# A change to a kernel

A Trainium2 kernel in raw Bass. Each change is traced through the code before it is run; then its result is given, and at the end why.

## The inputs

From the reference program:

~~~python
D_MODEL = 1024
BATCH = 1
SEQ = 512
DEPTH = 2
GRID_W = 64
CTX_LEN = 256
HEAD_DIM = 64
NA_HEADS = 6
NA_DIM = NA_HEADS * HEAD_DIM
NA_ROWS = 8
NA_COLS = 16
NA_QBLOCK = 16
NA_KSPAN = 32
HG_HEADS = 6
HG_DK = 64
HG_DV = 64
HG_DIM = HG_HEADS * HG_DV
HG_CHUNK = 64
CONV_DIM = 256
CONV_WIDTH = 3
MIX_DIM = NA_DIM + HG_DIM + CONV_DIM
N_EXPERTS = 16
EXPERT_DIM = 512
EC_CAPACITY_FACTOR = 2
ROPE_BASE = 10000.0
NORM_EPS = 1e-6
N_MOD = 6
N_A_LAYERS = DEPTH // 2
N_B_LAYERS = DEPTH - N_A_LAYERS
A_HEADS = D_MODEL // (2 * HEAD_DIM)
A_VDIM = 2 * HEAD_DIM
A_QK_WIDTH = A_HEADS * 2 * HEAD_DIM
A_V_WIDTH = A_HEADS * A_VDIM
B_HEADS = D_MODEL // HEAD_DIM
B_WIDTH = B_HEADS * HEAD_DIM
FFN_HIDDEN = 256 * ((8 * D_MODEL // 3 + 255) // 256)
BLOCK_Q = 128
NUM_BUCKETS = 32
MAX_DISTANCE = 128
N_MOD_2 = 9
EPS = 1e-6
_drawn_inputs = setup_inputs
def setup_inputs(seed=0):
    out = dict(first_inputs(seed))
    for name, value in second_inputs(seed + 1).items():
        if name != "x":
            out[name + "_2"] = value
    return out
def setup_inputs(seed=0):
    import zlib
    import numpy as np
    out = dict(_drawn_inputs(seed))
    spreads = {}
    factors = {'na_q_norm': 8.0,
     'na_k_norm': 8.0,
     'na_rpb': 6.395,
     'hg_norm': 3.269,
     'norm_g_2': 7.381,
     'a_lambda_2': 37.638,
     'a_subln_g_2': 25.517,
     'kv_ada_b_2': 7.976,
     'kv_norm_g_2': 8.0,
     'final_g_2': 8.079}
    for name, (base, spread) in spreads.items():
        noise = np.random.default_rng([zlib.crc32(name.encode()), seed]).standard_normal(out[name].shape)
        drawn = base * np.exp(spread * noise) if base else spread * noise
        out[name] = jnp.asarray(drawn.astype(out[name].dtype))
    for name, factor in factors.items():
        out[name] = (out[name] * factor).astype(out[name].dtype)
    return out
~~~

## The kernel

This version passes the check below. Parts that the changes do not touch are left out, as marked.

~~~python
from contextlib import ExitStack
import numpy as np
import concourse.bass as bass
from concourse import mybir
F32 = mybir.dt.float32
I32 = mybir.dt.int32
U32 = mybir.dt.uint32
F32R = mybir.dt.float32r
ALU = mybir.AluOpType
ACT = mybir.ActivationFunctionType
AX = mybir.AxisListType.X
P = 128
D = 1024
KT = D // P
NLAT, NCTX = 512, 256
NTOK = NLAT + NCTX
# ... lines 17 to 30 left out
FT = FFN // P
FT_TILES = -(-FT // KT)
# ... lines 33 to 37 left out
TILE = KT * P
# ... lines 39 to 46 left out
N_PT = len(PT)
# ... lines 48 to 50 left out
    at, col = {}, 0
# ... lines 52 to 56 left out
        at[name] = col
# ... lines 58 to 61 left out
    at, col = {}, 0
    for name, n in [("ident", P), ("ones", P), ("blk", P), ("rot", P), ("iota", NLAT), ("ctx0", 1), ("win", 64),
                    ("causal", P), ("masks", 4 * P), ("eps", 1)]:
        at[name] = col
# ... lines 66 to 76 left out
    for dst in range(P):
        b, o = dst // 16 % 4, dst % 16
        base = dst - dst % DH
        src, sign = {0: (16 + o, -1.0), 1: (o, 1.0), 2: (48 + o, -1.0), 3: (32 + o, 1.0)}[b]
# ... lines 81 to 131 left out
FIRST = {}
_g = 0
for _name, _count in PLAN:
    FIRST[_name] = _g
# ... lines 136 to 141 left out
    def __init__(self, ctx, nc, name):
        self.sem = ctx.enter_context(nc.semaphore(name))
        self.count = 0
    def reserve(self, n):
        base = self.count
        self.count += n
        return base
def build(nc, wtile, wmod, conds, params, consts, rope, onehot, rpb, x_in, out, dbg=None, dbg_name="X", upto=99, limit=10 ** 9):
    with ExitStack() as ctx:
# ... lines 151 to 156 left out
        X = sb_split("X", KT * NTOK)
        H = sb_split("H", 8192)
        ring = sb_split("ring", SLOTS * TILE)
        PB = sb_split("PB", 23552)
# ... lines 161 to 164 left out
        mods, cur = (modc, modn), [0]
        coef = sb("coef", 64)
        spare = sb("spare", 2048)
# ... lines 168 to 171 left out
        rb, FROW = spare[:, 0:NTOK], spare[:, NTOK:NTOK + NLAT]
        X_R, H_R, ring_R, PB_R, small_R = (nc.alloc_sbuf_tensor_at(f"{name}_r", [P, n], F32R, offset=byte) for name, (byte, n) in at_byte.items())
        psum = ctx.enter_context(nc.psum_tensor("psum", [P, 8 * 512], F32))
        bank = [psum[:, 512 * i:512 * i + 512] for i in range(8)]
        rpb_rows = nc.dram_tensor("rpb_rows", (DEPTH * NA_HEADS, GRID_W, RPB_ROW), F32, kind="Internal").ap()
        rel_rows = nc.dram_tensor("rel_rows", (A_HEADS, P, REL_W), F32, kind="Internal").ap()
        x_save = nc.dram_tensor("x_save", (P, KT * NTOK), F32, kind="Internal").ap()
        kv_save = nc.dram_tensor("kv_save", (P, 8192), F32, kind="Internal").ap()
        cond_save = nc.dram_tensor("cond_save", (1, 3 * D), F32, kind="Internal").ap()
        h_rows = [nc.dram_tensor(f"h_rows_{l}", (NTOK, D), F32, kind="Internal").ap() for l in range(DEPTH)]
        fpos_save = nc.dram_tensor("fpos_save", (B_HEADS, NLAT), F32, kind="Internal").ap()
        sig = lambda name: Signal(ctx, nc, name)
        loaded = [ctx.enter_context(nc.semaphore(f"loaded{i}")) for i in range(SLOTS)]
        tile_used = ctx.enter_context(nc.semaphore("tile_used"))
# ... lines 186 to 188 left out
        act_freed, dve_freed = sig("act_freed"), sig("dve_freed")
        act_step, dve_step = sig("act_step"), sig("dve_step")
        part_ready, part_used = sig("part_ready"), sig("part_used")
        sums_ready = sig("sums_ready")
# ... lines 193 to 196 left out
        out_ready, out_copied = sig("out_ready"), sig("out_copied")
# ... lines 198 to 206 left out
        high_ready, low_ready = sig("high_ready"), sig("low_ready")
        x_saved, x_loaded = sig("x_saved"), sig("x_loaded")
        rope_loaded, bias_loaded = sig("rope_loaded"), sig("bias_loaded")
        mod_in = [sig(f"mod_in{b}") for b in range(4)]
# ... lines 211 to 217 stand in the diff
        prod_ready, hid_split = sig("prod_ready"), sig("hid_split")
        n_stream = min(N_TILES, limit)
        block = ctx.enter_context(nc.Block())
        Xv = X[:, :].rearrange("p (k t) -> p k t", k=KT)
        Hv = H[:, 0:KT * NTOK].rearrange("p (k t) -> p k t", k=KT)
        pt = lambda i, a=0, b=NTOK: PB[:, i * NTOK + a:i * NTOK + b]
        pr = lambda name, i=0, n=1: par[:, PCOL[name] + i:PCOL[name] + i + n]
        cn = lambda name, a, b: con[:, CCOL[name] + a:CCOL[name] + b]
        ident = cn("ident", 0, P)
        ones = cn("ones", 0, P)
# ... lines 228 to 230 left out
        mcol = lambda which, i: mods[cur[0]][:, 72 * which + i:72 * which + i + 1]
# ... lines 232 to 235 left out
        COND = [quarters(PB[:, N_PT * NTOK + i * D:N_PT * NTOK + (i + 1) * D]) for i in range(3)]
        MOD_WIN = [quarters(T[:, a:a + TILE]) for T, a in ((H, 6144), (H, 7168), (PB, 21504), (PB, 22528))]
        COND_FFN = Xv[:, 0:4, NLAT:NTOK]
        MOD_FFN = [quarters(spare[:, 0:TILE]), quarters(spare[:, TILE:2 * TILE]), Xv[:, 4:8, NLAT:NTOK]]
# ... lines 240 to 243 left out
        def stage(flowing=False, **programs):
# ... lines 245 to 260 left out
        V = lambda eng, ins: chain(eng, dve_step, ins)
        A = lambda eng, ins: chain(eng, act_step, ins)
# ... lines 263 to 285 left out
        def condition(eng, i, base, buf, into, crows, junk):
            if i >= 2:
                eng.wait_ge(mod_used.sem, base + i - 1)
            for w, crow in enumerate(crows):
                ins = nc.vector.scalar_tensor_tensor(buf if w == len(crows) - 1 else junk[i % 2], buf, 1.0, crow, ALU.mult, ALU.mult, accum_out=into(w))
            ins.then_inc(mod_used.sem, 1)
        def add_bias(eng, which, width, col, n, bias):
            for w in range(width):
                at = mods[which][:, 72 * w + col:72 * w + col + n]
# ... lines 295 to 303 stand in the diff
            def fetch(self, eng):
                nb = len(self.buffers)
                for i, (tile, which, col, width) in enumerate(self.jobs):
                    if i >= nb:
                        eng.wait_ge(mod_used.sem, self.b_used + i - nb + 1)
                    eng.dma_start(self.buffers[i % nb], quarters(wmod[tile])).then_inc(mod_in[i % nb].sem, 16)
            def apply(self, eng, step):
# ... lines 311 to 316 stand in the diff
            def finish(self, eng):
# ... lines 318 to 343 left out
            def ten(eng):
                eng.wait_ge(inputs_in.sem, n_in)
# ... lines 346 to 369 left out
        def token_parts(with_ctx):
            return [(0, NLAT, 0)] + ([(NLAT, NTOK, 1)] if with_ctx else [])
        part = lambda T, base, stride: (lambda k, a, b: T[:, base + k * stride + a:base + k * stride + b])
        WIDE = ((part(H, 0, NTOK), part(X, 0, NTOK)), (part(H_R, 0, NTOK), part(X_R, 0, NTOK)))
        SLIM = ((part(H, 0, NLAT), part(H, KT * NLAT, NLAT)), (part(H_R, 0, NLAT), part(H_R, KT * NLAT, NLAT)))
        MIXED = ((part(PB, 0, NTOK), part(PB, KT * NTOK, NTOK)), (part(PB_R, 0, NTOK), part(PB_R, KT * NTOK, NTOK)))
        def inverse_root(eng, sums, out, n):
            for dst, src in sums:
# ... lines 378 to 446 stand in the diff
                nc.vector.tensor_tensor(low(g0 + j), slot(g0 + j), high(j).bitcast(F32), ALU.subtract).then_inc(low_ready.sem, 1)
            def passes(eng, j):
                eng.wait_ge(high_ready.sem, hi0 + j + 1)
# ... lines 450 to 463 stand in the diff
                            eng.wait_ge(dve_freed.sem, fv + n_ctx[j - 1])
                    b = 2 * (j % 2)
# ... lines 466 to 473 stand in the diff
                                                          start=(not last and k == 0 and x == 0), stop=(last and k == KT - 1))
                    mm.then_inc(tile_used, 1)
            def sca(eng):
                for j in range(0 if weights else 2):
                    split_high(eng, j)
                for j in range(n):
                    if j + 2 < n:
                        split_high(eng, j + 2)
                    eng.wait_ge(tile_used, g0 + j + 1)
                    nc.scalar.activation(dest(j, 0), bank[2 * (j % 2)][:, 0:NLAT], ACT.Copy, scale=scale).then_inc(act_freed.sem, 1)
            def vec(eng):
                for j in range(0 if weights else 2):
                    split_low(eng, j)
                for j in range(n):
# ... lines 488 to 491 left out
                    if with_ctx[j]:
                        eng.wait_ge(tile_used, g0 + j + 1)
                        nc.vector.tensor_copy(dest(j, 1), bank[2 * (j % 2) + 1][:, 0:NCTX]).then_inc(dve_freed.sem, 1)
                if beside is not None:
                    beside[0].finish(eng)
# ... lines 497 to 510 stand in the diff
                for j in range(n):
                    c, q = divmod(j, 4)
                    for w_part, x_parts in passes(eng, j):
# ... lines 514 to 523 left out
            def sca(eng):
                for j in range(2):
                    split_high(eng, j)
                for j in range(n):
                    if j + 2 < n:
                        split_high(eng, j + 2)
                    if j % 4 == 3:
                        eng.wait_ge(tile_used, g0 + j + 1)
                        for t in range(n_tok):
                            nc.scalar.copy(dest(j // 4, t), bank[ob(j // 4, t)][:, 0:width]).then_inc(act_freed.sem, 1)
# ... lines 534 to 536 left out
            stage(tensor=ten, scalar=sca, vector=vec)
        def residual(name, src, gate, with_ctx, parts_at, loaded_x=None):
# ... lines 539 to 545 stand in the diff
                    if j >= 2:
                        eng.wait_ge(dve_freed.sem, fv + j - 1)
# ... lines 548 to 557 left out
            def sca(eng):
                split_high(eng, 0)
                split_high(eng, 1)
                for k in range(KT):
                    nc.scalar.copy(parts_at[1][0](k, 0, end), src[:, k, 0:end]).then_inc(sums_ready.sem, 1)
                for j in range(2, KT):
                    split_high(eng, j)
            def vec(eng):
# ... lines 566 to 572 left out
                for j in range(KT):
# ... lines 574 to 576 left out
                    for a, e, w in token_parts(with_ctx):
                        ins = nc.vector.scalar_tensor_tensor(Xv[:, j, a:e], bank[2 * (j % 2) + w][:, 0:e - a], gate(w, j),
# ... lines 579 to 584 stand in the diff
                for i in range(2):
# ... lines 586 to 616 left out
            def ten(eng):
                for i in range(n):
                    eng.wait_ge(part_ready.sem, squared + i + 1)
                    if i >= n_banks:
                        eng.wait_ge(part_used.sem, read + i - n_banks + 1)
                    for a, b, w in parts(i):
                        mm = nc.tensor.matmul(bank[n_banks * w + i % n_banks][:, 0:b - a], blk, work[i][:, a:b], start=True, stop=True)
                    mm.then_inc(sums_ready.sem, 1)
# ... lines 625 to 639 left out
            def ten(eng):
                for i in range(n):
                    nc.tensor.matmul(bank[i], cn("rot", 0, P), tiles[i], start=True, stop=True).then_inc(part_ready.sem, 1)
# ... lines 643 to 792 left out
            def sca(eng):
                for dst, src in pairs:
                    eng.dma_start(dst, src).then_inc(side_dma.sem, 16)
                eng.wait_ge(side_dma.sem, end)
# ... lines 797 to 799 left out
            def sca(eng):
                eng.dma_start(H[:, 0:2 * NLAT], rope).then_inc(rope_loaded.sem, 16)
                eng.wait_ge(rpb_spread.sem, 16 * DEPTH * NA_HEADS)
                for h in range(NA_HEADS):
                    for up in range(2):
                        off = (l * NA_HEADS + h) * GRID_W * RPB_ROW + RPB_PAD + (1 - up) * RPB_C + NA_COLS - 1
                        src = bass.AP(tensor=rpb_rows.tensor, offset=off, ap=[[RPB_ROW - 1, 64], [RPB_C, 14], [1, GRID_W]])
                        eng.dma_start(BT[64 * up:64 * up + 64, h, :, :], src).then_inc(bias_loaded.sem, 16)
# ... lines 808 to 1117 left out
        def experts(l, with_ctx):
# ... lines 1119 to 1146 left out
            g0 = FIRST[f"exp_{l}"]
            n_tiles = 12 * N_EXP
            AHEAD = 4
# ... lines 1150 to 1156 stand in the diff
            middle = lambda e: range(gate_tile(e) + 8, min(gate_tile(e) + 12, n_tiles))
            later = lambda e: range(gate_tile(e) + 12, min(gate_tile(e) + 16, n_tiles)) if e else range(0)
# ... lines 1159 to 1393 left out
            def poo(eng):
                for t in range(ntt):
                    eng.wait_ge(tok_copied.sem, b_tc + 2 * t + 2)
                    eng.dma_start(h_rows[l][t * P:(t + 1) * P, :], HT[:, t, :]).then_inc(tok_stored.sem, 16)
                eng.wait_ge(index_ready.sem, b_ix + 1)
                eng.wait_ge(tok_stored.sem, b_ts + 16 * ntt)
                for e in range(N_EXP):
                    if e >= 2:
                        eng.wait_ge(gath_ready.sem, b_ga + 2 * (e - 2) + 2)
# ... lines 1403 to 1431 stand in the diff
                        mm.then_inc(tile_used, 1)
                eng.wait_ge(hid_split.sem, b_hs + FT)
# ... lines 1434 to 1457 left out
            def vec(eng):
# ... lines 1459 to 1470 left out
                def out(j):
                    eng.wait_ge(tile_used, tile_out(j))
                    nc.vector.scalar_tensor_tensor(Xv[:, j, 0:NLAT], bank[4 + j % 2][:, :], coef[:, 16 + j:17 + j], Xv[:, j, 0:NLAT],
                                                   ALU.mult, ALU.add).then_inc(dve_freed.sem, 1)
# ... lines 1475 to 1479 left out
                for t in range(2, n_out):
                    split_low(eng, n_in + t)
                    if t % FT_TILES == 0:
# ... lines 1483 to 1491 stand in the diff
        S3 = [PB[:, 16384 + b * 2 * NLAT:16384 + (b + 1) * 2 * NLAT] for b in range(2)]
        ET3 = [PB[:, 18432 + b * 2 * NLAT:18432 + (b + 1) * 2 * NLAT] for b in range(2)]
        BT2 = PB[:, 20480:20480 + 2048].rearrange("p (h n) -> p h n", h=A_HEADS)
        OTOK = H[:, 0:4096].rearrange("p (j n) -> p j n", j=4)
        KV = PB[:, 11776:11776 + 8192]
        FPOS = PB[0:B_HEADS, 19968:19968 + NLAT]
        O4 = PB[:, 4096:8192].rearrange("p (k t) -> p k t", k=KT)
# ... lines 1499 to 1503 left out
        def differential(weights, normed):
# ... lines 1505 to 1541 left out
                    def out(eng, o, r, h=h, j=j):
                        dst = OTOK[:, j, h * P:(h + 1) * P]
                        nc.vector.tensor_scalar(r[:, 1:2], r[:, 1:2], tiny[:, 9:10], None, ALU.mult)
                        V(eng, nc.vector.tensor_scalar(dst, o[:, 0, :], r[:, 0:1], None, ALU.mult))
                        return nc.vector.scalar_tensor_tensor(dst, o[:, 1, :], r[:, 1:2], dst, ALU.mult, ALU.add)
# ... lines 1547 to 1582 left out
            def n4(eng):
                for h in range(A_HEADS):
# ... lines 1585 to 1594 stand in the diff
            t1_ = small[0:N_EXP, 0:512]
# ... lines 1596 to 1610 left out
                V(eng, nc.vector.tensor_tensor_scan(t2_, con[0:B_HEADS, CCOL["ones"]:CCOL["ones"] + 1].broadcast_to([B_HEADS, NLAT]), t1_, 0.0, ALU.mult, ALU.add))
# ... lines 1612 to 1614 left out
            def keep(eng):
                eng.dma_start(kv_save, KV).then_inc(kv_saved.sem, 16)
                eng.dma_start(fpos_save, FPOS).then_inc(kv_saved.sem, 16)
                eng.wait_ge(kv_saved.sem, end)
# ... lines 1619 to 1622 left out
            stage(scalar=keep)
        def forgetting(weights, normed):
            end = kv_loaded.reserve(32) + 32
            project("wq", 0, 8, SLIM, lambda j, w: QK2(j), no_ctx(8), scale=DH ** -0.5, weights=weights, normed=normed)
            ready, fa = part_ready.reserve(B_HEADS), act_freed.reserve(B_HEADS)
            freed = dve_freed.reserve(1)
            def bias_rows(eng):
                for h in range(B_HEADS):
                    if h >= 2:
                        eng.wait_ge(act_freed.sem, fa + h - 1)
                    nc.tensor.matmul(bank[h % 2], ident[:, h:h + 1].broadcast_to([P, P]), FROW[:, :], start=True, stop=True).then_inc(part_ready.sem, 1)
# ... lines 1634 to 1644 left out
            for pair in range(B_HEADS // 2):
                OTP = small[:, (pair % 2) * NLAT:(pair % 2 + 1) * NLAT]
                for j in range(4):
                    nk = (j + 1) * P
                    def pre(eng, S, bs, pair=pair, j=j, nk=nk):
                        for m in range(2):
                            h = 2 * pair + m
                            ins = nc.vector.scalar_tensor_tensor(S[:, m, :], FK[:, h, 0:nk], FQ[:, j, h:h + 1], bank[bs[m]][:, 0:nk], ALU.add, ALU.add)
# ... lines 1653 to 1655 left out
                    units.append(dict(
                        nk=nk, width=DH, pre=pre, pre_a=None, out=scale_rows(OTP[:, j * P:(j + 1) * P]),
                        qk=[(m, 0, nk, QK2(pair)[64 * m:64 * m + 64, j * P:(j + 1) * P], KV[64 * m:64 * m + 64, pair * NLAT:pair * NLAT + nk]) for m in range(2)],
# ... lines 1659 to 1681 stand in the diff
                    a, b = ((0, NLAT), (NLAT, NTOK))[w]
                    return pt(PT[cols[j]], a, b)
                return at
# ... lines 1685 to 1691 stand in the diff
                    weights=weights, normed=normed, beside=besides[l])
            project_rows(f"win_{l}", N_PT, 2, NA_DIM, WIDE, lambda c, t: (VN, VI)[c][:, t, :], TT)
# ... lines 1694 to 1701 left out
            back = x_loaded.reserve(16) + 16
            stage(scalar=lambda eng, l=l: eng.dma_start(X[:, :], x_save if l else x_in).then_inc(x_loaded.sem, 16))
# ... lines 1704 to 1752 stand in the diff
                eng.dma_start(dbg, env[dbg_name][:, 0:dbg.shape[1]]).then_inc(side_dma.sem, 16)
# ... lines 1754 to 1758 left out
        stage(scalar=store)
# ... lines 1760 to 1762 left out
def feature_tiles(w, cols=None):
# ... lines 1764 to 1779 left out
    ins = [np.concatenate([row_tiles(g), row_tiles(u)]) for g, u in zip(gate, up)]
    outs = [w.reshape(4, P, TILE) for w in down]
    order = [ins[0]]
# ... lines 1783 to 1802 left out
    fam["wo0"], fam["wq"], fam["wo1"] = (feature_tiles(a[n][0]) for n in ("a_w_o_2", "b_w_q_2", "b_w_o_2"))
# ... lines 1804 to 1835 left out
~~~

## The check

Each version is built for the chip and then run in the instruction-level simulator with its race detector on. The run must end, and the outputs must be finite and agree with the reference within bounds. A version can fail by a data race, a semaphore race, a deadlock, NaN or inf, wrong values, a read of memory that it has not written, or a refusal by the build. The simulator fills memory that was never written with NaN and refuses most reads of bytes that still belong to an earlier tile.

## Change 1, to the kernel above

~~~diff
--- before.py
+++ after.py
@@ -211,7 +211,8 @@
         mod_start = [sig(f"mod_start{b}") for b in range(N_MOD_START // 2)]
         mod_used, cond_loaded, cond_ready, cond_saved = sig("mod_used"), sig("cond_loaded"), sig("cond_ready"), sig("cond_saved")
         params_in, x_in_loaded, rpb_spread = sig("params_in"), sig("x_in_loaded"), sig("rpb_spread")
-        tile_normed = sig("tile_normed")
+        tile_normed, tile_high = sig("tile_normed"), sig("tile_high")
+        square_ready, square_added, squares_summed = sig("square_ready"), sig("square_added"), sig("squares_summed")
         norm_ready, root_ready = sig("norm_ready"), sig("root_ready")
         kv_saved, kv_loaded = sig("kv_saved"), sig("kv_loaded")
         expo_ready, decay_ready, cell_ready = sig("expo_ready"), sig("decay_ready"), sig("cell_ready")
@@ -295,9 +296,9 @@
                 ins = nc.vector.tensor_tensor(at, at, bias, ALU.add)
             V(eng, ins)
         class Modulation:
-            def __init__(self, runs, buffers, crows, steps):
+            def __init__(self, runs, buffers, crows, steps, ready=0):
                 self.jobs = [(MOD_FIRST[name] + i, which, col + i, width) for name, first, n, which, col, width in runs for i in range(first, first + n)]
-                self.buffers, self.crows, self.steps = buffers, crows, steps
+                self.buffers, self.crows, self.steps, self.ready = buffers, crows, steps, ready
                 n, nb = len(self.jobs), len(buffers)
                 self.base = [mod_in[b].reserve(16 * len(range(b, n, nb))) for b in range(nb)]
                 self.b_used = mod_used.reserve(n)
@@ -311,6 +312,8 @@
                 n, nb = len(self.jobs), len(self.buffers)
                 for i, (tile, which, col, width) in enumerate(self.jobs):
                     if i * self.steps // n == step:
+                        if i == 0 and self.ready:
+                            eng.wait_ge(cond_loaded.sem, self.ready)
                         eng.wait_ge(mod_in[i % nb].sem, self.base[i % nb] + 16 * (i // nb + 1))
                         crows = self.crows[0:2] if width == 2 else self.crows[-1:]
                         condition(eng, i, self.b_used, self.buffers[i % nb], lambda w: mod_col(which, w, col), crows, junk)
@@ -378,69 +381,144 @@
                 ins = nc.scalar.activation(dst, src, ACT.Ln, bias=cn("eps", 0, 1), scale=1.0 / n)
             A(eng, ins)
             return nc.scalar.activation(out, out, ACT.Exp, scale=-0.5)
-        def norm_modulate(weight, shift, scale, with_ctx, split=None, saved=None, weights=None, flowing=False):
+        LOG_EXP = "natural_log_exp_and_others"
+        class Squares:
+            def __init__(self, updated, with_ctx, buffers, banks=(6, 7), last=(1, 1), by_part=False, freed=None, moved=None):
+                self.updated, self.buffers, self.banks, self.freed, self.moved = updated, buffers, banks, freed, moved
+                self.parts = token_parts(with_ctx)
+                self.direct = [KT - last[w] for _, _, w in self.parts]
+                order = [(k, w) for w in range(len(self.parts)) for k in range(KT)] if by_part else [(k, w) for k in range(KT) for w in range(len(self.parts))]
+                self.order, self.place = order, {x: i for i, x in enumerate(order)}
+                self.adds = [(k, w) for k, w in order if 1 <= k < self.direct[w]]
+                self.added = {x: i for i, x in enumerate(self.adds)}
+                self.b_ready, self.b_added, self.b_sum = square_ready.reserve(len(order)), square_added.reserve(len(self.adds)), squares_summed.reserve(1)
+                self.total = [spare[:, 1280 + a:1280 + b] for a, b, w in self.parts]
+            def square(self, k, w):
+                return self.buffers[w][k % len(self.buffers[w])]
+            def sca(self, eng, before_last):
+                for k, w in self.order:
+                    a, b, _ = self.parts[w]
+                    nb = len(self.buffers[w])
+                    if (k, w) == (KT - 1, 0):
+                        before_last(eng)
+                        nc.scalar.preload_act_table_set(LOG_EXP)
+                    self.updated(eng, k, w)
+                    if k >= nb:
+                        eng.wait_ge(square_added.sem, self.b_added + self.added[max(1, k - nb), w] + 1)
+                    src = Xv[:, k, a:b]
+                    if len(self.square(k, w).shape) == 3:
+                        src = src.rearrange("p (x t) -> p x t", x=2)
+                    nc.scalar.activation(self.square(k, w), src, ACT.Square).then_inc(square_ready.sem, 1)
+                    if self.moved is not None:
+                        self.moved(eng, k, w)
+            def poo(self, eng):
+                for k, w in self.adds:
+                    eng.wait_ge(square_ready.sem, self.b_ready + self.place[k, w] + 1)
+                    if k > 1:
+                        eng.wait_ge(square_added.sem, self.b_added + self.added[k - 1, w] + 1)
+                    before = self.square(0, w) if k == 1 else self.total[w]
+                    now, out = self.square(k, w), self.total[w]
+                    if len(now.shape) == 3:
+                        out = out.rearrange("p (x t) -> p x t", x=2)
+                        before = before if k == 1 else out
+                    nc.gpsimd.tensor_tensor(out, before, now, ALU.add).then_inc(square_added.sem, 1)
+            def ten(self, eng):
+                if self.freed is not None:
+                    self.freed(eng)
+                for a, b, w in self.parts:
+                    eng.wait_ge(square_added.sem, self.b_added + self.added[self.direct[w] - 1, w] + 1)
+                    out = bank[self.banks[w]][:, 0:b - a]
+                    nc.tensor.matmul(out, ones, self.total[w], start=True, stop=False)
+                    for k in range(self.direct[w], KT):
+                        eng.wait_ge(square_ready.sem, self.b_ready + self.place[k, w] + 1)
+                        mm = nc.tensor.matmul(out, ones, self.square(k, w), start=False, stop=(k == KT - 1))
+                mm.then_inc(squares_summed.sem, 1)
+        def norm_modulate(weight, shift, scale, with_ctx, squares, split=None, temp=None, saved=None, weights=None, flowing=True):
             parts = token_parts(with_ctx)
             end = parts[-1][1]
-            squared, summed, root = part_ready.reserve(KT), part_used.reserve(KT), root_ready.reserve(1)
+            root = root_ready.reserve(1)
             ready = norm_ready.reserve(KT)
-            sums = sums_ready.reserve(KT) if split else None
-            normed = tile_normed.reserve(KT) if split else None
-            sq = [PB[:, b * NTOK:b * NTOK + end] for b in range(2)]
+            highs, normed = (tile_high.reserve(KT), tile_normed.reserve(KT)) if split else (0, 0)
+            at = temp if split else (lambda k, a, b: Hv[:, k, a:b])
             def ten(eng):
-                for k in range(KT):
-                    eng.wait_ge(part_ready.sem, squared + k + 1)
-                    for a, b, w in parts:
-                        mm = nc.tensor.matmul(bank[6 + w][:, 0:b - a], ones, sq[k % 2][:, a:b], start=(k == 0), stop=(k == KT - 1))
-                    mm.then_inc(part_used.sem, 1)
-            at = split[0][1] if split else (lambda k, a, b: Hv[:, k, a:b])
+                if squares is not None:
+                    squares.ten(eng)
             def vec(eng):
-                if saved is not None:
-                    eng.wait_ge(x_saved.sem, saved)
                 if shift is not None:
                     for a, b, w in parts:
-                        V(eng, nc.vector.scalar_tensor_tensor(coef[:, 8 * w:8 * w + 8], mods[cur[0]][:, 72 * w + scale:72 * w + scale + 8],
-                                                              1.0, weight, ALU.add, ALU.mult))
+                        ins = nc.vector.scalar_tensor_tensor(coef[:, 8 * w:8 * w + 8], mods[cur[0]][:, 72 * w + scale:72 * w + scale + 8],
+                                                             1.0, weight, ALU.add, ALU.mult)
+                    V(eng, ins)
                 if weights:
                     weights[1](eng, 0)
                     weights[1](eng, 1)
-                eng.wait_ge(root_ready.sem, root + 1)
+                if squares is not None:
+                    eng.wait_ge(root_ready.sem, root + 1)
                 for k in range(KT):
-                    nc.vector.tensor_tensor(at(k, 0, end), Xv[:, k, 0:end], rb[:, 0:end], ALU.mult).then_inc(norm_ready.sem, 1)
-                if split:
-                    for k in range(KT):
-                        eng.wait_ge(sums_ready.sem, sums + k + 1)
-                        nc.vector.tensor_tensor(split[1][1](k, 0, end), at(k, 0, end), split[1][0](k, 0, end).bitcast(F32), ALU.subtract)\
-                            .then_inc(tile_normed.sem, 1)
-            def sca(eng):
-                for k in range(KT):
-                    if k >= 2:
-                        eng.wait_ge(part_used.sem, summed + k - 1)
-                    nc.scalar.activation(sq[k % 2], Xv[:, k, 0:end], ACT.Square).then_inc(part_ready.sem, 1)
+                    for a, b, w in parts:
+                        by = coef[:, 8 * w + k:8 * w + k + 1] if shift is not None else weight[:, k:k + 1]
+                        ins = nc.vector.scalar_tensor_tensor(at(k, a, b), Xv[:, k, a:b], by, rb[:, a:b], ALU.mult, ALU.mult)
+                    ins.then_inc(norm_ready.sem, 1)
+                if saved is not None:
+                    eng.wait_ge(x_saved.sem, saved)
+                for k in range(KT if split else 0):
+                    eng.wait_ge(tile_high.sem, highs + k + 1)
+                    for a, b, w in parts:
+                        ins = nc.vector.scalar_tensor_tensor(split[1][1](k, a, b), at(k, a, b), mcol(w, shift + k), split[1][0](k, a, b).bitcast(F32),
+                                                             ALU.add, ALU.subtract)
+                    ins.then_inc(tile_normed.sem, 1)
+            def split_first(eng):
                 if weights:
                     weights[0](eng, 0)
                     weights[0](eng, 1)
-                eng.wait_ge(part_used.sem, summed + KT)
-                inverse_root(eng, [(rb[:, a:b], bank[6 + w][:, 0:b - a]) for a, b, w in parts], rb[:, 0:end], D).then_inc(root_ready.sem, 1)
-                for k in range(KT):
+            def sca(eng):
+                if squares is not None:
+                    squares.sca(eng, split_first)
+                    eng.wait_ge(squares_summed.sem, squares.b_sum + 1)
+                    inverse_root(eng, [(rb[:, a:b], bank[squares.banks[w]][:, 0:b - a]) for a, b, w in parts], rb[:, 0:end], D).then_inc(root_ready.sem, 1)
+                else:
+                    split_first(eng)
+                for k in range(KT if shift is not None else 0):
                     eng.wait_ge(norm_ready.sem, ready + k + 1)
                     for a, b, w in parts:
-                        if shift is not None:
-                            ins = nc.scalar.activation(at(k, a, b), at(k, a, b), ACT.Identity,
-                                                       bias=mcol(w, shift + k), scale=coef[:, 8 * w + k:8 * w + k + 1])
-                        else:
-                            ins = nc.scalar.activation(at(k, a, b), at(k, a, b), ACT.Copy, scale=weight[:, k:k + 1])
+                        dst = split[1][0](k, a, b) if split else at(k, a, b)
+                        ins = nc.scalar.activation(dst, at(k, a, b), ACT.Identity, bias=mcol(w, shift + k))
                     if split:
-                        A(eng, ins)
-                        nc.scalar.copy(split[1][0](k, 0, end), at(k, 0, end)).then_inc(sums_ready.sem, 1)
-            stage(flowing=flowing, tensor=ten, vector=vec, scalar=sca)
-            return normed
-        def weight_parts(g0, n, high=lambda j: small_R[:, (j % 2) * TILE:(j % 2 + 1) * TILE], ahead=2):
+                        ins.then_inc(tile_high.sem, 1)
+            def poo(eng):
+                if squares is not None:
+                    squares.poo(eng)
+            stage(flowing=flowing, tensor=ten, vector=vec, scalar=sca, gpsimd=poo)
+            return highs, normed
+        def lines(T, at, n, width):
+            return [T[:, at + i * width:at + (i + 1) * width] for i in range(n)]
+        SLIM_SQUARES = [[X[:, 0:KT * NTOK].rearrange("p (k t) -> p k t", k=KT)[:, a:a + 2, NLAT:NTOK] for a in (4, 6)]]
+        SLIM_TEMP = part(H, KT * NLAT, NLAT)
+        WIDE_TEMP = part(PB, 8 * NTOK, NTOK)
+        def first_pair(eng, weights, out, src, parts, normed):
+            halves = [weights[3](eng, j) for j in range(2)]
+            for k in range(KT):
+                eng.wait_ge(tile_high.sem, normed[0] + k + 1)
+                for j in range(2):
+                    for z in range(2):
+                        for a, e, w in parts(j):
+                            nc.tensor.matmul(out(j, w)[:, 0:e - a], halves[j][z][:, k * P:(k + 1) * P], src[1][0](k, a, e), start=(k == 0 and z == 0), stop=False)
+            for j in range(2):
+                for k in range(KT):
+                    if j == 0:
+                        eng.wait_ge(tile_normed.sem, normed[1] + k + 1)
+                    for a, e, w in parts(j):
+                        mm = nc.tensor.matmul(out(j, w)[:, 0:e - a], halves[j][0][:, k * P:(k + 1) * P], src[1][1](k, a, e), start=False, stop=(k == KT - 1))
+                mm.then_inc(tile_used, 1)
+        def weight_parts(g0, n, high=lambda j: small_R[:, (j % 2) * TILE:(j % 2 + 1) * TILE], ahead=2, settled=None):
             low = lambda g: ring_R[:, (g % SLOTS) * TILE:(g % SLOTS + 1) * TILE]
             hi0, lo0 = high_ready.reserve(n), low_ready.reserve(n)
             def split_high(eng, j):
                 filled(eng, g0 + j)
                 if j >= ahead:
                     eng.wait_ge(tile_used, g0 + j - ahead + 1)
+                elif settled is not None:
+                    eng.wait_ge(tile_used, settled)
                 nc.scalar.copy(high(j), slot(g0 + j)).then_inc(high_ready.sem, 1)
             def split_low(eng, j):
                 eng.wait_ge(high_ready.sem, hi0 + j + 1)
@@ -450,14 +528,20 @@
                 yield high(j), (0, 1)
                 eng.wait_ge(low_ready.sem, lo0 + j + 1)
                 yield low(g0 + j), (0,)
-            return split_high, split_low, passes
+            def halves(eng, j):
+                eng.wait_ge(high_ready.sem, hi0 + j + 1)
+                eng.wait_ge(low_ready.sem, lo0 + j + 1)
+                return high(j), low(g0 + j)
+            return split_high, split_low, passes, halves
         def project(name, first, n, src, dest, with_ctx, scale=1.0, weights=None, normed=None, beside=None):
             g0 = FIRST[name] + first
             fa, fv = act_freed.reserve(n), dve_freed.reserve(sum(with_ctx))
             n_ctx = [sum(with_ctx[:j]) for j in range(n)]
-            split_high, split_low, passes = weights or weight_parts(g0, n)
+            split_high, split_low, passes, _ = weights or weight_parts(g0, n)
             def ten(eng):
-                for j in range(n):
+                if normed is not None:
+                    first_pair(eng, weights, lambda j, w: bank[2 * j + w], src, lambda j: token_parts(with_ctx[j]), normed)
+                for j in range(0 if normed is None else 2, n):
                     if j >= 2:
                         eng.wait_ge(act_freed.sem, fa + j - 1)
                         if n_ctx[j - 1]:
@@ -466,8 +550,6 @@
                     for w_part, x_parts in passes(eng, j):
                         last = len(x_parts) == 1
                         for k in range(KT):
-                            if normed is not None and j == 0 and not last:
-                                eng.wait_ge(tile_normed.sem, normed + k + 1)
                             for x in x_parts:
                                 for a, e, w in token_parts(with_ctx[j]):
                                     mm = nc.tensor.matmul(bank[b + w][:, 0:e - a], w_part[:, k * P:(k + 1) * P], src[1][x](k, a, e),
@@ -497,14 +579,14 @@
                     for bias in beside[1]:
                         add_bias(eng, *bias)
             def fetch(eng):
-                eng.wait_ge(tile_normed.sem, normed + 1)
+                eng.wait_ge(tile_normed.sem, normed[1] + 1)
                 beside[0].fetch(eng)
             stage(flowing=normed is not None, tensor=ten, scalar=sca, vector=vec, **(dict(gpsimd=fetch) if beside is not None else {}))
         def project_rows(name, first, groups, width, src, dest, n_tok):
             g0 = FIRST[name] + first
             n = 4 * groups
             fa = act_freed.reserve(n_tok * groups)
-            split_high, split_low, passes = weight_parts(g0, n)
+            split_high, split_low, passes, _ = weight_parts(g0, n)
             ob = lambda c, t: (n_tok * c + t) % 8
             before = lambda c, t: n_tok * c + t - 8
             def ten(eng):
@@ -539,7 +621,7 @@
             g0 = FIRST[name]
             fv = dve_freed.reserve(KT)
             ready, highs = part_ready.reserve(KT), sums_ready.reserve(KT)
-            split_high, split_low, passes = weight_parts(g0, KT)
+            split_high, split_low, passes, _ = weight_parts(g0, KT)
             end = NTOK if with_ctx else NLAT
             def ten(eng):
                 for j in range(KT):
@@ -579,6 +661,7 @@
                                                              Xv[:, j, a:e], ALU.mult, ALU.add)
                     ins.then_inc(dve_freed.sem, 1)
             stage(tensor=ten, scalar=sca, vector=vec)
+            return lambda eng, k, w: eng.wait_ge(dve_freed.sem, fv + k + 1)
         def conv(l, with_ctx):
             def vec(eng):
                 end = NTOK if with_ctx else NLAT
@@ -1150,7 +1233,7 @@
             high = [T[:, z + b * TILE:z + (b + 1) * TILE] for T, z in ((PB_R, high_at), (H_R, wide_at)) for b in range(2)]
             XG = [T.rearrange("p (k m) -> p k m", k=KT) for T in (small_R[:, 384:384 + KT * ROWS], H_R[:, wide_at + 2 * TILE:wide_at + 2 * TILE + KT * ROWS])]
             HIDT = [T.rearrange("p (f m) -> p f m", f=4) for T in (small_R[:, 1152:1152 + 4 * ROWS], PB_R[:, 23040:23040 + 4 * ROWS])]
-            split_high, split_low, passes = weight_parts(g0, n_tiles, lambda j: high[j % AHEAD], AHEAD)
+            split_high, split_low, passes, _ = weight_parts(g0, n_tiles, lambda j: high[j % AHEAD], AHEAD)
             gate_tile = lambda e: 12 * e - 4 if e else 0
             down_tile = lambda e: 12 * e + (16 if e < N_EXP - 1 else 8)
             fresh = lambda e: range(gate_tile(e) + 4, gate_tile(e) + 8)
@@ -1403,29 +1486,30 @@
                     eng.indirect_dma_start(out=XT[e % 2][0:M, :], out_offset=None, in_=h_rows[l][0:ntt * P, :],
                                            in_offset=bass.IndirectOffsetOnAxis(ap=row_of[:, e:e + 1], axis=0)).then_inc(rows_in[e % 2].sem, 16)
             stage(tensor=ten, scalar=sca, vector=vec, gpsimd=poo)
+            return lambda eng, k, w: eng.wait_ge(out_copied.sem, b_mt + KT * w + k + 1)
         def swiglu_weights(l, s):
             high = [small_R[:, 0:TILE], PB_R[:, 2 * FT * NLAT:2 * FT * NLAT + TILE]]
-            return weight_parts(FIRST[f"ffi_{l}{s}"], 2 * FT + KT * FT_TILES, lambda j: high[j % 2])
+            first = FIRST[f"ffi_{l}{s}"]
+            return weight_parts(first, 2 * FT + KT * FT_TILES, lambda j: high[j % 2], settled=first)
         def swiglu(l, s, gate, weights, normed, beside=None):
             g0 = FIRST[f"ffi_{l}{s}"]
             n_in, n_out = 2 * FT, KT * FT_TILES
             HID2 = [PB_R[:, z * FT * NLAT:(z + 1) * FT * NLAT] for z in range(2)]
             SGF = [small[:, TILE + 512 * b:TILE + 512 * b + 512] for b in range(2)]
-            split_high, split_low, passes = weights
+            split_high, split_low, passes, _ = weights
             b_gt, b_pr, b_hh, b_hs = gate_ready.reserve(FT), prod_ready.reserve(FT), hid_ready.reserve(FT), hid_split.reserve(FT)
             fv2 = dve_freed.reserve(KT)
             tile_out = lambda j: g0 + n_in + FT_TILES * (j + 1)
             hid = lambda z, p: HID2[z][:, p * NLAT:(p + 1) * NLAT]
             def ten(eng):
-                for p in range(FT):
+                first_pair(eng, weights, lambda j, w: bank[j], SLIM, lambda j: token_parts(False), normed)
+                for p in range(1, FT):
                     if p >= 2:
                         eng.wait_ge(prod_ready.sem, b_pr + p - 1)
                     for z in range(2):
                         for w_part, x_parts in passes(eng, 2 * p + z):
                             last = len(x_parts) == 1
                             for k in range(KT):
-                                if p == 0 and z == 0 and not last:
-                                    eng.wait_ge(tile_normed.sem, normed + k + 1)
                                 for x in x_parts:
                                     mm = nc.tensor.matmul(bank[2 * (p % 2) + z][:, :], w_part[:, k * P:(k + 1) * P], SLIM[1][x](k, 0, NLAT),
                                                           start=(not last and k == 0 and x == 0), stop=(last and k == KT - 1))
@@ -1483,9 +1567,10 @@
                         out(t // FT_TILES - 1)
                 out(KT - 1)
             def fetch(eng):
-                eng.wait_ge(tile_normed.sem, normed + KT)
+                eng.wait_ge(tile_normed.sem, normed[1] + KT)
                 beside[0].fetch(eng)
             stage(flowing=True, tensor=ten, scalar=sca, vector=vec, **(dict(gpsimd=fetch) if beside is not None else {}))
+            return lambda eng, k, w: eng.wait_ge(dve_freed.sem, fv2 + k + 1)
         QK2 = lambda i: PB[:, i * NLAT:(i + 1) * NLAT]
         V2 = PB[:, 8192:8192 + 4096].rearrange("p (t n) -> p t n", t=4)
         O2 = PB[:, 12288:12288 + 4096].rearrange("p (k t) -> p k t", k=KT)
@@ -1585,10 +1670,10 @@
                     eng.wait_ge(part_ready.sem, ready + h + 1)
                     nc.scalar.activation(O2[:, h, :], bank[h % 2], ACT.Copy, scale=pr("subln")).then_inc(act_freed.sem, 1)
             stage(tensor=n3, scalar=n4)
-            residual("wo0", O2, lambda w, j: mcol(0, 40 + j), False, SLIM)
-        def shared_kv():
-            weights = weight_parts(FIRST["kvw"], 8)
-            normed = norm_modulate(pr("kv_g", 0, 8), 72, 80, False, SLIM, None, weights)
+            return residual("wo0", O2, lambda w, j: mcol(0, 40 + j), False, SLIM)
+        def shared_kv(updated):
+            weights = weight_parts(FIRST["kvw"], 8, settled=FIRST["kvw"])
+            normed = norm_modulate(pr("kv_g", 0, 8), 72, 80, False, Squares(updated, False, SLIM_SQUARES), SLIM, SLIM_TEMP, None, weights)
             project("kvw", 0, 8, SLIM, lambda j, w: KV[:, j * NLAT:(j + 1) * NLAT], no_ctx(8), weights=weights, normed=normed)
             project_rows("kvw", 8, 2, 512, SLIM, lambda c, t: KV[:, 4096 + t * D + 512 * c:4096 + t * D + 512 * c + 512], 4)
             z = FROW[0:N_EXP, :]
@@ -1659,23 +1744,27 @@
                         pv=lambda m, t, pair=pair: V3[:, t, (2 * pair + m) * DH:(2 * pair + m + 1) * DH],
                         finish=([OTP[:, x * P:(x + 1) * P] for x in range(4)], O4[:, pair, :]) if j == 3 else None))
             attention(units, S4, ET4, rb[:, 0:128], [(0, 1), (2, 3)])
-            residual("wo1", O4, lambda w, j: mcol(0, 40 + j), False, SLIM)
+            return residual("wo1", O4, lambda w, j: mcol(0, 40 + j), False, SLIM)
         begin()
         for l in range(DEPTH):
             need_ctx = l < DEPTH - 1
             cur[0] = l
             if upto <= 1: break
-            saved = None
             if l:
-                saved = x_saved.reserve(16) + 16
+                saved = x_saved.reserve(32) + 32
                 cond_in = cond_loaded.reserve(16) + 16
-                def keep(eng):
-                    eng.dma_start(x_save, X[:, :]).then_inc(x_saved.sem, 16)
-                    eng.dma_start(PB[:, N_PT * NTOK:N_PT * NTOK + 3 * D], cond_save.broadcast_to([P, 3 * D])).then_inc(cond_loaded.sem, 16)
-                    eng.wait_ge(cond_loaded.sem, cond_in)
-                stage(scalar=keep)
-            weights = weight_parts(FIRST[f"win_{l}"], N_PT)
-            normed = norm_modulate(pr("norm1", 8 * l, 8), 0, 8, True, WIDE, saved, weights, flowing=l == 0)
+                def keep(eng, k, w):
+                    if w == 1 and k in (3, 7):
+                        cols = slice((k - 3) * NTOK, (k + 1) * NTOK)
+                        eng.dma_start(x_save[:, cols], X[:, cols]).then_inc(x_saved.sem, 16)
+                    if w == 1 and k == 7:
+                        eng.dma_start(PB[:, N_PT * NTOK:N_PT * NTOK + 3 * D], cond_save.broadcast_to([P, 3 * D])).then_inc(cond_loaded.sem, 16)
+                squares = Squares(updated, True, [lines(PB, 14336, 3, NLAT), lines(PB, 15872, 2, NCTX)], (5, 0), (2, 1), True,
+                                  lambda eng: updated(eng, 1, 1), keep)
+            else:
+                squares = Squares(lambda eng, k, w: None, True, [lines(PB, 0, 2, NLAT), lines(PB, 1024, 2, NCTX)])
+            weights = weight_parts(FIRST[f"win_{l}"], N_PT, settled=FIRST[f"win_{l}"] if l else None)
+            normed = norm_modulate(pr("norm1", 8 * l, 8), 0, 8, True, squares, WIDE, WIDE_TEMP, saved if l else None, weights)
             if upto <= 2: break
             def dest(cols):
                 def at(j, w):
@@ -1685,7 +1774,7 @@
             besides = [
                 (Modulation([("mod1_0", 16, 32, 0, 0, 2), ("mod1_1", 0, 16, 1, 0, 2)], MOD_WIN, COND, N_PT),
                  [(0, 2, 16, 32, pr("b_mod", 16, 32)), (1, 2, 0, 16, pr("b_mod", 48, 16))]) if l == 0 else None,
-                (Modulation([("mod1_1", 16, 32, 1, 0, 2), ("mod2_0", 0, 16, 0, 0, 1)], MOD_WIN, COND, N_PT),
+                (Modulation([("mod1_1", 16, 32, 1, 0, 2), ("mod2_0", 0, 16, 0, 0, 1)], MOD_WIN, COND, N_PT, cond_in),
                  [(1, 2, 16, 32, pr("b_mod", 64, 32)), (0, 1, 0, 16, pr("ada_b", 0, 16))]) if l == 1 else None]
             n_ctx_free = {PT[i] for i in list(range(CB0, CB0 + 6)) + list(range(Q0, K0)) + list(range(G0, CB0))}
             project(f"win_{l}", 0, N_PT, WIDE, dest(IN_ORDER), [need_ctx or j not in n_ctx_free for j in range(N_PT)],
@@ -1704,49 +1793,47 @@
             if upto <= 6: break
             recurrence(l, need_ctx)
             if upto <= 7: break
-            residual(f"wout_{l}", Hv, lambda w, j: mcol(w, 16 + j), need_ctx, MIXED, back)
+            updated = residual(f"wout_{l}", Hv, lambda w, j: mcol(w, 16 + j), need_ctx, MIXED, back)
             if upto <= 8: break
-            norm_modulate(pr("norm2", 8 * l, 8), 24, 32, need_ctx)
-            experts(l, need_ctx)
+            norm_modulate(pr("norm2", 8 * l, 8), 24, 32, need_ctx, Squares(updated, need_ctx, [lines(PB, 12288, 2, NLAT), lines(PB, 13312, 2, NCTX)]))
+            updated = experts(l, need_ctx)
             if upto <= 9: break
         if upto >= 20:
             for l in range(DEPTH):
                 cur[0] = l
                 if l == 1:
-                    shared_kv()
+                    shared_kv(updated)
+                    weights = swiglu_weights(l, 0)
+                    normed = norm_modulate(pr("norm_g", 24 * l, 8), 0, 8, False, None, SLIM, SLIM_TEMP, None, weights, flowing=False)
                 else:
-                    cond_in = cond_loaded.reserve(16) + 16
-                    def restore(eng):
-                        for k in range(4):
+                    cond_in = cond_loaded.reserve(64) + 64
+                    def restore(eng, k, w):
+                        if k < 4:
                             eng.dma_start(Xv[:, k, NLAT:NTOK], cond_save[:, 2 * D + 256 * k:2 * D + 256 * (k + 1)].broadcast_to([P, 256])).then_inc(cond_loaded.sem, 16)
-                        eng.wait_ge(cond_loaded.sem, cond_in + 48)
-                    cond_loaded.reserve(48)
-                    stage(scalar=restore)
-                weights = swiglu_weights(l, 0)
-                normed = norm_modulate(pr("norm_g", 24 * l, 8), 0, 8, False, SLIM, None, weights)
-                first = (Modulation([("mod2_0", 16, 56, 0, 0, 1), ("mod2_1", 0, 24, 1, 0, 1)], MOD_FFN, [COND_FFN], 2 * FT),
+                    weights = swiglu_weights(l, 0)
+                    squares = Squares(updated, False, [lines(PB, 14336, 3, NLAT)], (5, 0), (2, 1), True, lambda eng: updated(eng, 1, 0), restore)
+                    normed = norm_modulate(pr("norm_g", 24 * l, 8), 0, 8, False, squares, SLIM, SLIM_TEMP, None, weights)
+                first = (Modulation([("mod2_0", 16, 56, 0, 0, 1), ("mod2_1", 0, 24, 1, 0, 1)], MOD_FFN, [COND_FFN], 2 * FT, cond_in),
                          [(0, 1, 16, 56, pr("ada_b", 16, 56)), (1, 1, 0, 24, pr("ada_b", 72, 24))]) if l == 0 else None
-                swiglu(l, 0, 16, weights, normed, first)
+                updated = swiglu(l, 0, 16, weights, normed, first)
                 if upto == 21 + 3 * l: break
                 if l == 1:
                     def fetch(eng):
                         eng.dma_start(KV, kv_save).then_inc(kv_loaded.sem, 16)
                         eng.dma_start(FPOS, fpos_save).then_inc(kv_loaded.sem, 16)
                     stage(scalar=fetch)
-                weights = weight_parts(FIRST["wq" if l else "qkv"], 8 if l else 16)
-                normed = norm_modulate(pr("norm_g", 24 * l + 8, 8), 24, 32, False, SLIM, None, weights)
-                if l == 0:
-                    differential(weights, normed)
-                else:
-                    forgetting(weights, normed)
+                name = "wq" if l else "qkv"
+                weights = weight_parts(FIRST[name], 8 if l else 16, settled=FIRST[name])
+                normed = norm_modulate(pr("norm_g", 24 * l + 8, 8), 24, 32, False, Squares(updated, False, SLIM_SQUARES), SLIM, SLIM_TEMP, None, weights)
+                updated = forgetting(weights, normed) if l else differential(weights, normed)
                 if upto == 22 + 3 * l: break
                 weights = swiglu_weights(l, 1)
-                normed = norm_modulate(pr("norm_g", 24 * l + 16, 8), 48, 56, False, SLIM, None, weights)
+                normed = norm_modulate(pr("norm_g", 24 * l + 16, 8), 48, 56, False, Squares(updated, False, SLIM_SQUARES), SLIM, SLIM_TEMP, None, weights)
                 second = (Modulation([("mod2_1", 24, 48, 1, 0, 1), ("kvmod", 0, 16, 1, 72, 1)], MOD_FFN, [COND_FFN], 2 * FT),
                           [(1, 1, 24, 48, pr("ada_b", 96, 48)), (1, 1, 72, 16, pr("kv_b", 0, 16))]) if l == 0 else None
-                swiglu(l, 1, 64, weights, normed, second)
+                updated = swiglu(l, 1, 64, weights, normed, second)
                 if upto == 23 + 3 * l: break
-            norm_modulate(pr("final_g", 0, 8), None, None, False)
+            norm_modulate(pr("final_g", 0, 8), None, None, False, Squares(updated, False, SLIM_SQUARES))
         def store(eng):
             if dbg is not None:
                 env = dict(X=X, H=H, PB=PB, modc=modc, modn=modn, lbc=lbc, spare=spare)
~~~

### Trace

1. Inventory in diff order.
- Signals: `tile_high`, `square_ready`, `square_added`, `squares_summed` are added.
- `Modulation` gains `ready`, a wait on `cond_loaded` at job 0.
- `Squares`: ACT squares, gpsimd adds into `spare[1280:2048]`, and PE sums with `ones` into banks 6/7 or 5/0.
- `norm_modulate`: product with coef goes to `temp`, ACT writes high, DVE writes low. It is flowing by default.
- `first_pair` does tiles 0 and 1 together. `weight_parts` gains `settled` and `halves`.
- `project`, `project_rows`, `residual`, experts and swiglu unpack four values. `residual`, `experts` and `swiglu` return `updated` waits.
- Stage removals: l=1 `keep` and the FFN `restore` move into `Squares.moved`.
- `shared_kv` and layer 1's first FFN norm share one root (`squares=None`).

2. Square slots, nb=2, last=1. k=0 goes to slot 0 and k=1 to slot 1. k=2 waits for `added[max(1,0)]`, and add 1 reads squares 0 and 1, so slot 0 is free. k=4 waits for add 2. k=7 goes to slot 1 after add 5. k=6 is in slot 0, added by gpsimd (direct=7), and k=7 goes to PE directly. With nb=3, last=2: k=6 in slot 0 after add 3, k=7 in slot 1 after add 4, direct=6, adds 1..5. The tail squares are never overwritten before PE reads them.

3. Gpsimd chain. Add k reads `total` written by add k-1, possibly the same Q7 core, and the wait `added[k - 1, w] + 1` orders it explicitly. Add 1 reads square 0, whose increment precedes square 1's on ACT, which is strict FIFO. Operands are all SBUF, so GpSimd is legal. The 3-D case views `total` as `(x t)`, x=2, matching `Xv[:, 4:6, 512:768]`.

4. PE sum. `start=True` on `total`, then the direct squares, `stop` at k=7; one increment after the last part. MATMULs complete in order, so it covers both banks. The ACT Ln read waits for it.

5. Banks. Could the sum land on a bank still being read? Residual uses banks `2*(j%2)+w`, i.e. 0..3, and swiglu outputs use 4 and 5; the sums use 6 and 7. After experts, banks 5 and 0 are used, with `freed` waiting for item (1,1) or (1,0). Bank 0 also waits for add (6,1), hence item 14 of 16. The output rotation in experts is left out, so bank 5's last reader cannot be checked; the chosen item is specific enough to suggest it was derived.

6. `first_pair` has no bank wait. Banks 0..3 were evacuated by the stage before, such as residual, experts or swiglu. PE waits for `tile_high` k=0, which follows `norm_ready`, which follows the root, which follows squares of all k, each after `updated`. Those evacuations are therefore done, and bank 0 of the square sum has been read by Ln before the root signal.

7. Accumulation in `first_pair`. Each (j,w) has its own bank. `start` occurs only at k=0,z=0; then high×high, low×high, and high×low with `stop` at k=7. These are the same three products as before. Tile 0 increments `tile_used` after its last matmul, tile 1 after its own. `split_high(2)` waits for g0+1 and is met. PE waits for `low_ready` of tiles 0 and 1, both made by DVE inside the norm before the root wait. No cycle.

8. In-place split. `SLIM_TEMP` is `part(H, 4096, 512)`, the same place as SLIM's low half. DVE writes the product, ACT reads it for high, `tile_high` is signalled, and DVE overwrites it elementwise with low. The read by ACT is finished by then, and the read/write of DVE is at equal addresses. `WIDE_TEMP` is PB 6144..12288. Could `project` outputs in PB overwrite it early? Tile 0's `tile_used` needs all eight `tile_normed`, so no.

9. X as low half in WIDE. DVE computes all eight products first, then waits for `x_saved`, then writes X. `keep` issues two DMAs at (3,1) and (7,1): columns 0..3071 and 3072..6143, 16 each, matching `reserve(32) + 32`. By part order, all latent squares precede the context ones, so both slices are final.

10. Condition rows. At l=1 the DMA fills PB 18432..21504 (24 tiles of 768) and `Modulation` waits for `cond_in` on DVE before the first use. In the FFN, four DMAs match `reserve(64) + 64`. `cond_in` of that pass replaces the former `cond_in + 48`. Does `SLIM_SQUARES` destroy `COND_FFN`? It uses Xv rows 4..7; the condition is in rows 0..3.

11. `MOD_FFN` overlaps `total` (spare 1024..2048) and `SLIM_SQUARES` (rows 4..7). In swiglu the modulation uses 2·FT=44 steps, and the outputs follow. ACT squares wait for `dve_freed` fv2+1, behind the applied jobs on DVE. The exact place of `apply` is left out. The next fetch waits for `normed[1] + KT`, after all squares. `FROW` (768..1280) is untouched by `total`.

12. Early weight split. ACT writes `small_R` tiles 0 and 1 while the previous stage may still run. `settled` waits for `tile_used >= FIRST[...]`, so PE has finished the previous tiles. After swiglu, SGF (small 1024..2048) was consumed before the down tiles. `swiglu_weights` uses PB 22528..23552; experts' HIDT at 23040 is read by weight matmuls only as far as printed. Whether the experts' final combination reads `small` or that PB part is left out.
ACT waits there before `updated(7,0)`, but the last tile's operands were issued in ACT's earlier program and DVE's evacuations need nothing later from ACT. No deadlock shows.

13. Residual wout and norm2. `MIXED` takes PB 0..12288, squares take 12288..13824: disjoint. Hv is rewritten only after the root, when residual has read it all.

14. `coef`: the writes for the two parts share one chained wait; DVE is FIFO and the last increment covers both. The identity activation now uses bias only, the coefficient is in the product, and low = (temp+shift)-high: the same arithmetic. For the final norm the weight column is a `[P,1]` scalar and DVE writes Hv; the following stage is not flowing.

15. Layer 1 with `squares=None`: rb must survive `shared_kv`. After its norm, printed SBUF writes there go to `small`, the ring, `FROW`, KV; rb is spare 0..768, and FROW starts at 768. The latent columns of X are unchanged, and the norm is non-flowing.

16. At l=0 gpsimd now writes spare 1280..2048 while `begin` may still run on DVE. The buffers of `begin` are left out, as are the experts' PB 14336..16384 uses; neither printed line shows a clash. `preload_act_table_set` names a real set holding Ln and Exp; Square and Copy fillers stay available in it.

17. Weighing. Counts, slots and orders close on printed lines. The riskiest new access is the early ACT write of weight highs and squares beside a still running stage; `eng.wait_ge(tile_used, settled)` and the `updated` waits close it as far as shown. The remaining doubt is left-out scratch in experts and `begin`. The forecast is a pass.

Verdict before the run: it passes the check (chance of passing: 77 in 100).

### Result

The version deadlocked.

~~~text
DeadlockException: Deadlock detected!
simulate(): machine quiescent with 61 timeline(s) still parked — deadlock:
  core 0 I-30223: parked on SemWait { wait: SyncWait { sync_type: semaphore, id: 190, ant_name: Some("root_ready"), wait_mode: sem_ge_imm, wait_value: Some(40), wait_reg: None }, receive_overhead_ns: 7 }
  core 0 I-30284: parked on SemWait { wait: SyncWait { sync_type: semaphore, id: 189, ant_name: Some("norm_ready"), wait_mode: sem_ge_imm, wait_value: Some(79), wait_reg: None }, receive_overhead_ns: 8 }
[cut]
~~~

## Trying a fix

The cut message shows a wait for `root_ready` at 40 and one for `norm_ready` at 79. With 8 reservations per norm, 79 is 72 + 6 + 1: likely the tenth call of `norm_modulate`, before `forgetting`. Its DVE waits at `root + 1`, so its products never start and ACT waits on them. The ninth call, layer 1's first FFN norm, passes `squares=None`. The change skips `inverse_root(...).then_inc(root_ready.sem, 1)` and the DVE wait there, but still runs `root = root_ready.reserve(1)`. The base thus runs one ahead of the semaphore, and every later wait asks for one increment too many. A repair must reserve only where ACT increments. An extra increment would balance the count but signal no new root. `norm_ready` is incremented in both forms, and the square counts are reserved only in `Squares`.

~~~diff
--- before.py
+++ after.py
@@ -437,5 +437,5 @@
             parts = token_parts(with_ctx)
             end = parts[-1][1]
-            root = root_ready.reserve(1)
+            root = root_ready.reserve(1) if squares is not None else 0
             ready = norm_ready.reserve(KT)
             highs, normed = (tile_high.reserve(KT), tile_normed.reserve(KT)) if split else (0, 0)
~~~

The ninth norm now reserves nothing and increments nothing, so the tenth call waits for the increment its own ACT program gives, and later bases agree too. The unused zero is read by no wait, because the one use of `root` stands under `squares is not None`. No memory or ordering is added. The risk is what the deadlock hid: the flowing norms after `fetch`, the early weight split after `forgetting`, and the final norm have not yet run to the end. Chance of passing: 82 in 100.

The patched version deadlocked.

~~~text
DeadlockException: Deadlock detected!
simulate(): machine quiescent with 22 timeline(s) still parked — deadlock:
  core 0 I-32460: parked on DeviceAcquire { device: Engine { engine: PE, component: WAIT_STAGE }, role: OTHER, parts: DeviceParts { mask: 65535, mode: 0 } }
  core 0 I-32460: parked on SemWait { wait: SyncWait { sync_type: semaphore, id: 186, ant_name: Some("square_ready"), wait_mode: sem_ge_imm, wait_value: Some(104), wait_reg: None }, receive_overhead_ns: 29 }
  core 0 I-32461: parked on DeviceAcquire { device: Engine { engine: PE, component: WAIT_STAGE }, role: OTHER, parts: DeviceParts { mask: 65535, mode: 0 } }
  core 0 I-32471: parked on SemWait { wait: SyncWait { sync_type: semaphore, id: 190, ant_name: Some("root_ready"), wait_mode: sem_ge_imm, wait_value: Some(40), wait_reg: None }, receive_overhead_ns: 7 }
[cut]
~~~

### A second try, on top of the first

The first fault is gone: `root_ready` at 40 is now the eleventh norm, after `forgetting`, and a second fault shows. PE waits for `square_ready` at 104: the earlier norms' 3 × 16 + 6 × 8 = 96 squares, plus 8, so square 7 is missing. DVE is at its root wait, past both `split_low` calls, so ACT has passed `split_first`. What remains for ACT, likely in the cut part, is `updated` for k=7, added by the change in `residual`: `dve_freed` at `fv + k + 1`. `forgetting` reserves one `dve_freed` as `freed`; no printed line increments it, and likely none does. The old waits reach only `fv + 6` and tolerate a base one too high; `fv + 8` does not. The reservation must match the increments. Mending it there corrects `residual` and the last `swiglu` alike.

~~~diff
--- before.py
+++ after.py
@@ -1711,5 +1711,5 @@
             project("wq", 0, 8, SLIM, lambda j, w: QK2(j), no_ctx(8), scale=DH ** -0.5, weights=weights, normed=normed)
             ready, fa = part_ready.reserve(B_HEADS), act_freed.reserve(B_HEADS)
-            freed = dve_freed.reserve(1)
+            freed = dve_freed.reserve(0)
             def bias_rows(eng):
                 for h in range(B_HEADS):
~~~

With nothing reserved, the eight evacuations of `residual` bring `dve_freed` to exactly `fv + 8`, so square 7 runs and the root follows. The final norm, which waits on `fv2 + 8` of the last `swiglu`, is mended by the same base. The name `freed` stays bound for any left-out use. The risk is that a left-out line does increment it, which would make later waits pass one evacuation early, or that `attention` holds the surplus instead. Chance of passing: 82 in 100.

The patched version passed the check.

Both counts now close: the run ends and passes, though nothing was run on a chip. The patch cures both faults and gives up no overlap. That ACT stood at the `dve_freed` wait was inferred from a cut message, and that nothing increments the `freed` count was guessed at left-out lines. The pass supports both, but shows only that one reserved count too many stood before `residual`. `reserve(0)` leaves an empty reservation. The first try's "72 + 6 + 1" is false: with no products, ACT would stop at k = 0, so the base is 78 and six counts likely come from left-out lines.

## Why change 1 failed

The rule comes from the code: a `reserve` advances a Python count, so a reserved count needs an increment, on the same condition, wherever a later wait cannot be met without it. Before the change every `norm_modulate` call ran `inverse_root` with its increment, so the unconditional reservation was right.

The second fault follows the same rule on `dve_freed`. Its spare reservation was older than the change and harmless while no wait reached the last counts of the block.

A chip would hang too, since an unsatisfiable semaphore wait is what the Trainium skill's hang debugging page lists as a hang cause.

The trace in hindsight. Step 15 went wrong. It visited the `squares=None` call, asked only whether `rb` survives, and never set `root = root_ready.reserve(1)` beside the increment inside `if squares is not None`. Step 17's "Counts, slots and orders close" assumed this count. Step 6's chain, in which `norm_ready` follows the root, does not hold for that call either, since its DVE program has no root wait; that call passes `flowing=False`.

No step visited `freed = dve_freed.reserve(1)` against the new `return lambda eng, k, w: eng.wait_ge(dve_freed.sem, fv + k + 1)`. With that spare reservation the semaphore stands at fv - 1 when `residual` begins, so its eight increments reach only fv + 7. The old wait at j = 7 is met by the seventh of them; the new one at k = 7 is never met.

Step 5's "item 14 of 16" holds only when items are counted from zero: add (6,1) rests on `b_mt + KT * w + k + 1`, which is the 15th increment.

To carry over. When a change makes a stage's increments conditional, or makes waits reach the last count of a block, match every `reserve` on that semaphore with its increments, including in the skipped branch and in older unused reservations.
